# Two-layer hybrid trunk: forgetting attention, gated linear recurrence, convolutional FFN

A Trainium2 kernel in raw Bass, and a series of changes to it. Each change is traced through the code, then its result is given.

SP streams weight units into four `stage` slots, Pool splits each unit into `w_hi` and `w_lo`, and the tensor engine forms each product with a weight unit from three matmuls of high and low parts into eight PSUM banks. The vector and scalar engines carry the residual stream `x` (KT = 8 tiles) through residual sums, two layer norms per layer, a convolutional feed-forward block and a sigmoid gate on an embedding. Layer 0 mixes tokens by attention with forget rows, layer 1 by a gated linear recurrence. The engines are ordered by counting semaphores: `unit_split` and `unit_used` for weight slots, `tile_read` for banks, `x_hi_ready` and `x_lo_ready` for operand tiles, and `gated` and `emb_added` for the gate. Several of these open with a credit for buffers that start free, and SP finally stores the eight tiles of `x`.

## The inputs

The reference program's inputs, by name, type and shape:

~~~text
x: float32 [1, 512, 1024]
p: float32 [2, 1, 512, 256]
a_w_in: float32 [1, 1024, 3088]
a_b_f: float32 [1, 16]
a_w_out: float32 [1, 1024, 1024]
b_w_in: float32 [1, 1024, 2048]
b_conv_w: float32 [1, 4, 1024]
b_conv_b: float32 [1, 1024]
b_w_a: float32 [1, 8, 128, 128]
b_b_a: float32 [1, 8, 128]
b_w_i: float32 [1, 8, 128, 128]
b_b_i: float32 [1, 8, 128]
b_lam: float32 [1, 1024]
b_w_out: float32 [1, 1024, 1024]
f_w_up: float32 [2, 1024, 5632]
f_conv_w: float32 [2, 3, 5632]
f_conv_b: float32 [2, 5632]
f_w_down: float32 [2, 2816, 1024]
ln1_g: float32 [2, 1024]
ln1_b: float32 [2, 1024]
ln2_g: float32 [2, 1024]
ln2_b: float32 [2, 1024]
ple_w: float32 [2, 256, 1024]
ple_gate_w: float32 [2, 1024, 1024]
ple_gate_b: float32 [2, 1024]
~~~

## The kernel

This version passes the check below. Parts that the changes do not touch are left out, as marked.

~~~python
from contextlib import ExitStack
import concourse.bass as bass
from concourse import mybir
F32 = mybir.dt.float32
F32R = mybir.dt.float32r
BF16 = mybir.dt.bfloat16
ALU = mybir.AluOpType
ACT = mybir.ActivationFunctionType
AX_X = mybir.AxisListType.X
P = 128
SEQ = 512
D_MODEL = 1024
DEPTH = 2
HEADS = 16
HEAD_DIM = D_MODEL // HEADS
D_FF = 2816
D_PLE = 256
CONV_F = 3
CONV_B = 4
LN_EPS = 1e-5
ALPHA = (2.0 * DEPTH) ** 0.25
KT = D_MODEL // P
FT = D_FF // P
PAIRS = HEADS // 2
PLE_TILES = D_PLE // P
QT = SEQ // P
UNIT = KT * P
OUT_TOGETHER = 5
SHIFT_TILES = 3
SLOTS = 4
TURN_AT = 2
FIRST_AT = (1, 1, 4, 5, 6)
SECOND_AT = (0, 1, 3, 4, 5)
GATES_AT = (1, 4)
PARTS_AT = 4
PLE_AT = (1, 3)
EMB_READ = (0, 3, 5, 6, 7, 8, 8, 8, 8, 8)
MASKED = -3.0e38
LOG1P_TERMS = [1.0 / (2 * n + 1) for n in range(9)]
COLS = {}
def _columns():
    at = 0
    for layer in range(DEPTH):
        for name, n in (("ln1_g", KT), ("ln1_b", KT), ("ln2_g", KT), ("ln2_b", KT), ("gate_b", KT),
                        ("conv", 2 * FT * (CONV_F + 1))):
            COLS[name, layer] = at
            at += n
    for name, n in (("rg_conv", KT * (CONV_B + 1)), ("rg_ba", KT), ("rg_bi", KT), ("rg_lam", KT)):
        COLS[name] = at
        at += n
    return at
N_COLS = _columns()
class Phase:
    def __init__(self, slots, iters, widths, first, filled, lead):
        self.slots, self.iters, self.widths, self.first, self.filled, self.lead = (
            slots, iters, widths, first, filled, lead)
    def unit(self, i, r):
        return i * len(self.slots) + (self.first + r)
    def fills(self, i, r):
        s = self.slots[r]
        return i * self.slots.count(s) + (self.filled[s] + self.slots[:r + 1].count(s))
    def slot_free(self, i, r):
        return i * len(self.slots) + (self.first + r + 1 + SLOTS - self.lead[r])
    def done(self, i, r):
        return i * len(self.slots) + (self.first + r + 1 + SLOTS)
# ... lines 66 to 87 left out
def hybrid_trunk_kernel(nc, xT, pT, w_square, w_down, w_forget, b_forget, w_lru, columns, outT):
    phases = plan()
    with ExitStack() as ctx:
        def sem(name):
            return ctx.enter_context(nc.semaphore(name))
        start = (nc.sbuf_base + 63) // 64 * 64
        size = 207 * 1024
        ctx.enter_context(nc.sbuf_tensor("arena", [P, size // 4], F32))
# ... lines 96 to 176 left out
        banks = [ctx.enter_context(nc.psum_tensor(f"bank{n}", [P, SEQ], F32)) for n in range(8)]
        c_dram = nc.dram_tensor("forget_rows", (HEADS, 2, SEQ), F32, kind="Internal").ap()
        unit_loaded = [sem(f"unit_loaded{s}") for s in range(SLOTS)]
        unit_split = sem("unit_split")
        unit_used = sem("unit_used")
        x_loaded = [sem(f"x_loaded{n}") for n in range(KT // 2)]
        fg_w_loaded, cols_loaded = sem("fg_w_loaded"), sem("cols_loaded")
        consts_set = sem("consts_set")
        x_hi_ready, x_lo_ready = sem("x_hi_ready"), sem("x_lo_ready")
        mix_hi_ready, mix_lo_ready = sem("mix_hi_ready"), sem("mix_lo_ready")
        fg_done, fg_chan, fg_turned, fg_abs, fg_exp, fg_steps, fg_summed, fg_rows = (
            sem(n) for n in ("fg_done", "fg_chan", "fg_turned", "fg_abs", "fg_exp", "fg_steps", "fg_summed",
                             "fg_rows"))
        fg_stored, row_loaded = sem("fg_stored"), sem("row_loaded")
        q_read, q_ready, kv_read, k_ready = sem("q_read"), sem("q_ready"), sem("kv_read"), sem("k_ready")
        vt_done, vt_read = sem("vt_done"), sem("vt_read")
        s_done, max_ready, exp_ready, probs_ready = (sem("s_done"), sem("max_ready"), sem("exp_ready"),
                                                     sem("probs_ready"))
        pt_done, pt_read, pv_done = sem("pt_done"), sem("pt_read"), sem("pv_done")
        o_read = sem("o_read")
        tile_read = {n: sem(f"{n}_read") for n in phases if n not in ("qkv", "rgx", "rgg")}
        part_sum, shift_done, shift_ready, parts_ready, sum_ready, mean_done, var_done, var_ready = (
            sem(n) for n in ("part_sum", "shift_done", "shift_ready", "parts_ready", "sum_ready", "mean_done",
                             "var_done", "var_ready"))
        dev_ready, diag_ready, spread_done, scaled = (
            sem(n) for n in ("dev_ready", "diag_ready", "spread_done", "scaled"))
        dist_ready, square_done = sem("dist_ready"), sem("square_done")
        conv_first, conv_done, gelu_done, h_ready, h_hi_ready, h_lo_ready = (
            sem(n) for n in ("conv_first", "conv_done", "gelu_done", "h_ready", "h_hi_ready", "h_lo_ready"))
        p_loaded, p_hi_ready, p_lo_ready, gated, emb_added = (
            sem(n) for n in ("p_loaded", "p_hi_ready", "p_lo_ready", "gated", "emb_added"))
        lru_w_loaded = sem("lru_w_loaded")
        lam_exp, lam_abs = sem("lam_exp"), sem("lam_abs")
        rg_first, rg_conv, rg_gates, rg_sig, rg_input, rg_sqrt, rg_state, rg_gelu, rg_y = (
            sem(n) for n in ("rg_first", "rg_conv", "rg_gates", "rg_sig", "rg_input", "rg_sqrt", "rg_state",
                             "rg_gelu", "rg_y"))
        emb_done = sem("emb_done")
        stored = sem("stored")
        block = ctx.enter_context(nc.Block())
        def unit_start(widths, r):
            return sum(widths[:r % 3])
        def one(t, m):
            return t[:, m, :] if isinstance(m, int) else t[:, bass.ds(m, 1), :].rearrange("p a n -> p (a n)")
        def next_tiles(r):
            return ((), (0,), (1,), (2, 3))[r]
        @block.sync
        def _(sp):
            for n in range(KT // 4):
                sp.dma_start(x[:, 2 * n:2 * n + 2, :], xT[:, 2 * n:2 * n + 2, :]).then_inc(x_loaded[n], 16)
            square_first = [0]
            for name, ph in phases.items():
                base = square_first[0]
                n = len(ph.slots)
                with sp.Fori(0, ph.iters) as i:
                    for r, s in enumerate(ph.slots):
                        sp.wait_ge(unit_split, ph.slot_free(i, r))
                        w = ph.widths[r]
                        if name.startswith("down"):
                            c = unit_start(ph.widths, r)
                            src = w_down[bass.ds(i * (n // 3) + (int(name[-1]) * KT + r // 3), 1), :, c:c + w]
                        elif name in ("rgx", "rgg"):
                            at_unit = base + (r // 2) * 4 + r % 2 + (2 if name == "rgg" else 0)
                            src = w_square[bass.ds(i * 2 * n + at_unit, 1), :, :]
                        else:
                            src = w_square[bass.ds(i * n + (base + r), 1), :, :]
                        sp.dma_start(stage[:, s, 0:w],
                                     src.rearrange("a p n -> (a p) n")).then_inc(unit_loaded[s], 16)
                if name == "gate0":
                    sp.wait_ge(unit_used, phases["down0"].done(KT // 2 - 1, 5))
                    sp.dma_start(w_ai[:], w_lru.rearrange("m p n -> p m n")).then_inc(lru_w_loaded, 16)
                if name == "rgg":
                    square_first[0] += 2 * ph.iters * n
                elif name != "rgx" and not name.startswith("down"):
                    square_first[0] += ph.iters * n
            for m in range(KT):
                sp.wait_ge(emb_added, 4 + KT + m + 1)
                sp.dma_start(outT[m], x[:, m, :]).then_inc(stored, 16)
            sp.wait_ge(stored, 16 * KT)
        @block.gpsimd
        def _(pool):
            pool.sem_inc(unit_split, SLOTS)
            pool.memset(waiter[:], 0.0)
            pool.memset(shift_of[:], 1.0 / (SHIFT_TILES * P))
            pool.memset(mean_of[:], 1.0 / D_MODEL)
            pool.memset(less_shift[:], -1.0 / P)
            pool.memset(ident[:], 1.0)
            pool.memset(ident_bf[:], 1.0)
            pool.memset(mask_bf[:], 0.0)
            pool.memset(up_to[:], 1.0)
            pool.drain()
            pool.memset(q_a[HEAD_DIM:HEAD_DIM + 2, :, :].bitcast(F32), 1.0)
            pool.drain()
            for m in (ident, ident_bf):
                pool.affine_select(out=m[:], in_=m[:], compare_op=ALU.is_equal, fill=0.0, base=0,
                                   pattern=[[-1, P]], channel_multiplier=1)
            pool.affine_select(out=up_to[:, 0:P], in_=up_to[:, 0:P], compare_op=ALU.is_ge, fill=0.0, base=0,
                               pattern=[[1, P]], channel_multiplier=-1)
            pool.affine_select(out=mask_bf[:], in_=mask_bf[:], compare_op=ALU.is_ge, fill=MASKED, base=0,
                               pattern=[[-1, P]], channel_multiplier=1)
            pool.drain()
            pool.sem_inc(consts_set, 1)
            for ph in phases.values():
                with pool.Fori(0, ph.iters) as i:
                    for r, s in enumerate(ph.slots):
                        w = ph.widths[r]
                        pool.wait_ge(unit_loaded[s], ph.fills(i, r) * 16)
                        pool.wait_ge(unit_used, ph.slot_free(i, r))
                        pool.tensor_tensor(waiter[:], waiter[:], waiter[:], ALU.mult)
                        pool.drain()
                        pool.tensor_scalar(w_hi[:, s, 0:w], stage[:, s, 0:w], 1.0, 0.0, ALU.mult, ALU.add)
                        pool.drain()
                        pool.tensor_tensor(w_lo[:, s, 0:w], stage[:, s, 0:w], w_hi[:, s, 0:w].bitcast(F32),
                                           ALU.subtract).then_inc(unit_split, 1)
        @block.tensor
        def _(pe):
            pe.sem_inc(unit_used, SLOTS)
            def unit_ready(ph, i, r):
                pe.wait_ge(unit_split, ph.done(i, r))
            def three(out, s, c, m_hi, m_lo, first, last):
                pe.matmul(out, w_hi[:, s, c:c + P], m_hi, start=first, stop=False)
                pe.matmul(out, w_hi[:, s, c:c + P], m_lo, start=False, stop=False)
                return pe.matmul(out, w_lo[:, s, c:c + P], m_hi, start=False, stop=last)
            def whole_tile(ph, i, r, bank, hi, lo, beside={}):
                unit_ready(ph, i, r)
                for k in range(KT):
                    if k - 1 in beside:
                        beside[k - 1]()
                    mm = three(banks[bank][:], ph.slots[r], k * P, hi[:, k, :], lo[:, k, :], k == 0, k == KT - 1)
                mm.then_inc(unit_used, 1)
            def norm_shift(n):
                pe.wait_ge(part_sum, n + 1)
                pe.matmul(banks[6][:], shift_of[:], part_total[:], start=True, stop=True).then_inc(shift_done, 1)
            def token_sums(c, src, weights, start, stop):
                for t in range(QT):
                    mm = pe.matmul(banks[6][:, c + t:c + t + 1], src[:, t * P:(t + 1) * P], weights,
                                   start=start and t == 0, stop=stop, skip_group_check=True)
                return mm
            def norm_parts(n, step):
                if step == 0:
# ... lines 316 to 322 left out
            def norm_sums(n):
                pe.wait_ge(sum_ready, n + 1)
                pe.matmul(banks[7][:], mean_of[:], x[:, KT - 1, :], start=False, stop=True).then_inc(mean_done, 1)
                token_sums(0, x[:, KT - 1, :], mean_of[:, 0:1], False, True)
                pe.wait_ge(square_done, (n + 1) * KT)
                token_sums(QT, dist[:, (KT - 1) % 2, :], mean_of[:, 0:1], False, True).then_inc(var_done, 1)
            def norm_spread(n):
                for t in range(QT):
                    pe.wait_ge(diag_ready, n * QT + t + 1)
                    mm = pe.matmul(banks[6][:, t * P:(t + 1) * P], mean_of[:], dist[:, 0, t * P:(t + 1) * P],
                                   start=True, stop=True, skip_group_check=True)
                mm.then_inc(spread_done, 1)
# ... lines 335 to 340 left out
            def turn_forget():
                pe.wait_ge(consts_set, 1)
                pe.wait_ge(fg_chan, 1)
                for t in range(QT):
                    mm = pe.transpose(banks[6][:, t * HEADS:(t + 1) * HEADS], z_chan[:, t * P:(t + 1) * P],
                                      ident[0:HEADS, 0:HEADS])
                mm.then_inc(fg_turned, 1)
# ... lines 348 to 355 left out
            S_AT = [(3, 384), (4, 0), (3, 0), (2, 0)]
            def project(j, r, bank, beside={}):
                whole_tile(qkv, j, r, bank, x_hi, x_lo, beside)
# ... lines 359 to 374 left out
            PT_AT = [(5, 0), (6, 0), (5, 0), (5, 256)]
# ... lines 376 to 397 left out
            def turn_values(j):
                pe.wait_ge(kv_read, j * 2 + 2)
                pe.wait_ge(o_read, j + 1)
                for t in range(QT):
                    mm = pe.transpose(banks[7][:, t * P:(t + 1) * P], v_chan[:, t * P:(t + 1) * P], ident[:])
                mm.then_inc(vt_done, 1)
            def head(j, h, at):
# ... lines 405 to 410 left out
                return {k: (lambda todo=todo: [step() for step in todo]) for k, todo in beside.items()}
            pe.wait_ge(x_lo_ready, KT)
            project(0, 0, 0, {1: turn_forget})
            project(0, 1, 1, {3: sum_forget})
# ... lines 415 to 424 left out
            EARLY_OUT = [(k, r) for r in range(3) for k in range(KT - 1)]
# ... lines 426 to 441 left out
            def square_phase(name, hi, lo, hi_ready, lo_ready, count, together, wide, between=None,
# ... lines 443 to 449 left out
                for k, r, part in steps:
                    if (k, r) in started:
                        continue
                    if k == 0 and part == high:
                        unit_ready(ph, 0, r)
                        pe.wait_ge(tile_read[name], r + 1)
                        if bank_free is not None:
                            bank_free(r)
                    if (k, part) not in waited:
                        waited.add((k, part))
                        pe.wait_ge(hi_ready if part == high else lo_ready, count + k + 1)
                    s, c = ph.slots[r], k * P
                    if part == high:
# ... lines 463 to 470 left out
                with pe.Fori(1, ph.iters) as i:
                    for r in range(4):
                        pe.wait_ge(tile_read[name], i * 4 + (r + 1))
                        whole_tile(ph, i, r, r, hi, lo, beside_last if r == 3 else {})
            def down_tile(name, layer, i, half, beside={}):
                ph = phases[name]
                pe.wait_ge(tile_read[name], i * 2 + (half + 1))
                k = 0
                for part in range(3):
# ... lines 480 to 490 left out
            def down_rounds(name, layer, a, b):
                with pe.Fori(a, b) as i:
                    for half in range(2):
                        down_tile(name, layer, i, half)
            def ple_tiles(name, layer, a, b):
                ph = phases[name]
                for m in range(a, b):
                    r, c = m // 4, m % 4
                    if c == 0:
                        unit_ready(ph, 0, r)
                    pe.wait_ge(p_lo_ready, (layer + 1) * 2)
                    if m >= 4:
                        pe.wait_ge(tile_read[name], m - 3)
                    for k in range(PLE_TILES):
                        mm = three(banks[2 + m % 4][:], ph.slots[r], (c * 2 + k) * P, p_hi[:, k, :], p_lo[:, k, :],
# ... lines 506 to 510 left out
                if b == KT:
                    pe.wait_ge(tile_read[name], KT - 2)
            def rest_of_layer(layer):
                square_phase(f"out{layer}", mix_hi, mix_lo, mix_hi_ready, mix_lo_ready, layer * KT,
                             OUT_TOGETHER, 4, lambda: norm_shift(2 * layer),
                             rg_bank_free if layer else None, () if layer else EARLY_OUT,
                             {PARTS_AT + step: (lambda step=step: norm_parts(2 * layer, step)) for step in range(3)})
                norm_sums(2 * layer)
                norm_spread(2 * layer)
                square_phase(f"up{layer}", x_hi, x_lo, x_hi_ready, x_lo_ready, (layer * 3 + 1) * KT, KT, 3)
                pe.wait_ge(tile_read[f"up{layer}"], 4 + 2 * FT - 2)
                down_rounds(f"down{layer}", layer, 0, KT // 4)
                norm_shift(2 * layer + 1)
                down_rounds(f"down{layer}", layer, KT // 4, KT // 2 - 1)
                down_tile(f"down{layer}", layer, KT // 2 - 1, 0)
                down_tile(f"down{layer}", layer, KT // 2 - 1, 1,
                          {2 * KT - 4 + 2 * step: (lambda step=step: norm_parts(2 * layer + 1, step))
                           for step in range(3)})
                ple_tiles(f"ple{layer}", layer, 0, PLE_AT[0])
                norm_sums(2 * layer + 1)
                ple_tiles(f"ple{layer}", layer, PLE_AT[0], PLE_AT[1])
                norm_spread(2 * layer + 1)
                ple_tiles(f"ple{layer}", layer, PLE_AT[1], KT)
                square_phase(f"gate{layer}", x_hi, x_lo, x_hi_ready, x_lo_ready, (layer * 3 + 2) * KT, KT, 3)
            def rg_bank_free(r):
                pe.wait_ge(mix_lo_ready, KT + r + 1)
# ... lines 537 to 546 left out
            def rg_tile(name, m, bank, beside={}):
                whole_tile(phases[name], m // 4, m % 4, bank, next_hi, next_lo, beside)
            pe.wait_ge(tile_read["gate0"], 4 + KT)
            pe.wait_ge(x_lo_ready, 3 * KT + 1)
            rg_tile("rgx", 0, 0, {k: (lambda k=k: pe.wait_ge(x_lo_ready, 3 * KT + k + 2)) for k in range(KT - 1)})
            rg_tile("rgx", 1, 1)
            pe.wait_ge(lru_w_loaded, 16)
# ... lines 554 to 562 left out
            for m in range(2, KT):
                if m < 6:
                    pe.wait_ge(rg_sig, KT - 1 if m < 4 else KT)
                    pe.wait_ge(rg_input, KT - 1 if m < 4 else KT)
                else:
                    pe.wait_ge(rg_state, m + 1)
# ... lines 569 to 571 left out
        def _(dve):
# ... lines 573 to 588 left out
            def norm_tile(n, m):
                xm = x[:, m, :]
                dve.tensor_tensor(dist[:, m % 2, :], xm, shift[:], ALU.subtract).then_inc(dist_ready, 1)
            def layer_norm(n, layer, g):
                def center(m):
                    dve.tensor_tensor(x[:, m, :], x[:, m, :], banks[7][:], ALU.subtract)
                dve.wait_ge(mean_done, n + 1)
                center(0)
                center(1)
                dve.wait_ge(var_done, n + 1)
                dve.tensor_copy(norm_stat[:, 0:QT], banks[6][:, 0:QT])
                dve.drain()
                dve.tensor_tensor(norm_stat[:, 0:QT], banks[6][:, 0:QT], norm_stat[:, 0:QT], ALU.mult)
                dve.drain()
                dve.tensor_tensor(norm_stat[:, QT:2 * QT], banks[6][:, QT:2 * QT], norm_stat[:, 0:QT],
                                  ALU.subtract).then_inc(var_ready, 1)
                dve.wait_ge(dev_ready, n + 1)
                dve.reciprocal(norm_stat[:, 0:QT], norm_stat[:, QT:2 * QT])
                dve.drain()
                for t in range(QT):
                    dve.tensor_scalar(dist[:, 0, t * P:(t + 1) * P], ident[:], norm_stat[:, t:t + 1],
                                      float(D_MODEL), ALU.mult, ALU.mult).then_inc(diag_ready, 1)
                center(2)
                center(3)
                dve.drain()
                dve.wait_ge(spread_done, n + 1)
                for m in range(KT + 1):
                    if m < KT:
                        c = COLS[g, layer] + m
                        dve.scalar_tensor_tensor(x[:, m, :], x[:, m, :], cols[:, c:c + 1], banks[6][:],
                                                 ALU.mult, ALU.mult).then_inc(scaled, 1)
                    if m > 0:
                        dve.wait_ge(x_hi_ready, (x_round[0] * KT) + m)
                        dve.tensor_tensor(x_lo[:, m - 1, :], x[:, m - 1, :], x_hi[:, m - 1, :].bitcast(F32),
                                          ALU.subtract).then_inc(x_lo_ready, 1)
                    if m + 4 < KT:
                        center(m + 4)
                    dve.drain()
                x_round[0] += 1
            x_round = [0]
            def residual_phase(name, n, per_round, units):
                ph = phases[name]
                def residual(i, r, add_from, add_to):
                    dve.wait_ge(unit_used, ph.done(i, (r + 1) * units - 1))
                    xm = x[:, bass.ds(i * per_round + r, 1), :].rearrange("p a n -> p (a n)") \
                        if not isinstance(i, int) else x[:, i * per_round + r, :]
                    dve.scalar_tensor_tensor(xm, xm, ALPHA, banks[r][:], ALU.mult,
                                             ALU.add).then_inc(tile_read[name], 1)
                    dve.drain()
                    if add_from is not None:
                        dve.tensor_tensor(add_to, add_from, xm, ALU.add)
                def add_square(m, first):
                    dve.wait_ge(square_done, n * KT + m + 1)
                    if first:
                        dve.tensor_copy(squares[:], dist[:, 0, :])
                    else:
                        dve.tensor_tensor(squares[:], squares[:], dist[:, m % 2, :], ALU.add)
                    dve.drain()
                tiles = [(m // per_round, m % per_round) for m in range(KT)]
                residual(*tiles[0], None, None)
                residual(*tiles[1], x[:, 0, :], part_total[:])
                residual(*tiles[2], part_total[:], part_total[:])
                dve.drain()
                dve.sem_inc(part_sum, 1)
                residual(*tiles[3], part_total[:], total[:])
                dve.wait_ge(shift_ready, n + 1)
                for m in range(KT):
                    if m == KT - 1:
                        add_square(m - 1, False)
                        dve.sem_inc(parts_ready, 1)
                        residual(*tiles[m], None, None)
                        dve.sem_inc(sum_ready, 1)
                    elif m >= 4:
                        residual(*tiles[m], total[:], total[:])
                    norm_tile(n, m)
                    if 0 < m < KT - 1:
                        add_square(m - 1, m == 1)
            for m in range(KT):
                dve.wait_ge(x_hi_ready, m + 1)
                dve.tensor_tensor(x_lo[:, m, :], x[:, m, :], x_hi[:, m, :].bitcast(F32),
                                  ALU.subtract).then_inc(x_lo_ready, 1)
            x_round[0] = 1
            dve.wait_ge(fg_done, 1)
            dve.tensor_scalar(z_chan[:], banks[5][0:HEADS, :], bf[:, 0:1], None, ALU.add).then_inc(fg_chan, 1)
            z, e, r0, r1, acc, minus_log = (fg[:, n, :] for n in range(6))
            dve.wait_ge(fg_turned, 1)
# ... lines 675 to 680 left out
            dve.drain()
            dve.scalar_tensor_tensor(minus_log, acc, 2.0, z, ALU.mult, ALU.add).then_inc(fg_steps, 1)
            lz, le, l0, l1, l2 = (lam4[:, n, :] for n in range(5))
            c = COLS["rg_lam"]
# ... lines 685 to 712 left out
            def maxima(j, h):
                dve.wait_ge(s_done, j * 2 + (h + 1))
                for t, (bank, c) in ((3, (2, 0)), (2, (3, 0)), (0, (3, 384)), (1, (4, 0))):
                    mx = dve.tensor_reduce(stat[:, h, t:t + 1], banks[bank][:, c:c + (t + 1) * P], AX_X, ALU.max,
                                           negate=True)
                    mx.then_inc(max_ready, 1)
# ... lines 719 to 741 left out
            dve.tensor_tensor(c_rows[:, 1, :], banks[7][0:HEADS, :], c_rows[:, 0, :].bitcast(F32),
                              ALU.subtract).then_inc(fg_rows, 1)
            keys_low(0)
            dve.wait_ge(lam_exp, 1)
# ... lines 746 to 765 left out
            def conv_ffn(layer):
                name = f"up{layer}"
                base = COLS["conv", layer]
                with dve.Fori(0, FT // 2) as i:
                    for half in range(2):
                        for part in (1, 0):
                            r = half * 2 + part
                            c = (i * 4 + r) * (CONV_F + 1) + base
                            t = tmp[:, r, :]
                            dve.wait_ge(conv_first, layer * 2 * FT + i * 4 + (half * 2 + (2 - part)))
                            dve.scalar_tensor_tensor(t[:, 1:SEQ], banks[r][:, 0:SEQ - 1], cols[:, bass.ds(c + 1, 1)],
                                                     t[:, 1:SEQ], ALU.mult, ALU.add)
                            dve.drain()
                            dve.scalar_tensor_tensor(t[:, 2:SEQ], banks[r][:, 0:SEQ - 2], cols[:, bass.ds(c, 1)],
                                                     t[:, 2:SEQ], ALU.mult, ALU.add).then_inc(conv_done, 1)
                            dve.wait_ge(conv_done, layer * 2 * FT + i * 4 + (half * 2 + (2 - part)))
                        dve.sem_inc(tile_read[name], 2)
                        n = layer * FT + i * 2 + (half + 1)
                        dve.wait_ge(gelu_done, n)
                        dve.tensor_tensor(tmp[:, half * 2, :], tmp[:, half * 2, :], tmp[:, half * 2 + 1, :],
                                          ALU.mult).then_inc(h_ready, 1)
                        dve.wait_ge(h_hi_ready, n)
                        lo = h_lo[:, bass.ds(i * 2 + half, 1), :].rearrange("p a n -> p (a n)")
                        hi = h_hi[:, bass.ds(i * 2 + half, 1), :].rearrange("p a n -> p (a n)")
                        dve.tensor_tensor(lo, tmp[:, half * 2, :], hi.bitcast(F32), ALU.subtract)\
                            .then_inc(h_lo_ready, 1)
            def embed(layer):
                for k in range(PLE_TILES):
                    dve.wait_ge(p_hi_ready, layer * 2 + k + 1)
                    dve.tensor_tensor(p_lo[:, k, :], p_in[:, k, :], p_hi[:, k, :].bitcast(F32),
                                      ALU.subtract).then_inc(p_lo_ready, 1)
            def gate(layer):
                last = layer == DEPTH - 1
                with dve.Fori(0, 2) as i:
                    for r in range(4):
                        m = i * 4 + r
                        xm = x[:, bass.ds(m, 1), :].rearrange("p a n -> p (a n)")
                        dve.wait_ge(gated, i * 4 + (layer * KT + r + 1))
                        dve.tensor_tensor(tmp[:, r, :], tmp[:, r, :],
                                          emb[:, bass.ds(m, 1), :].rearrange("p a n -> p (a n)"), ALU.mult)
                        dve.drain()
                        dve.tensor_tensor(xm, xm, tmp[:, r, :], ALU.add).then_inc(emb_added, 1)
                        dve.drain()
                        if not last:
                            for m in next_tiles(r):
                                dve.wait_ge(x_hi_ready, i * 4 + (x_round[0] * KT + m + 1))
                                dve.tensor_tensor(one(next_lo, i * 4 + m), one(x, i * 4 + m),
                                                  one(next_hi, i * 4 + m).bitcast(F32),
                                                  ALU.subtract).then_inc(x_lo_ready, 1)
                x_round[0] += not last
            def rest_of_layer(layer):
                residual_phase(f"out{layer}", 2 * layer, 4, 1)
                dve.sem_inc(tile_read[f"up{layer}"], 4)
                layer_norm(2 * layer, layer, "ln1_g")
                dve.sem_inc(tile_read[f"down{layer}"], 2)
                conv_ffn(layer)
                embed(layer)
                residual_phase(f"down{layer}", 2 * layer + 1, 2, 3)
                layer_norm(2 * layer + 1, layer, "ln2_g")
                gate(layer)
            dve.sem_inc(h_lo_ready, 2)
            dve.sem_inc(emb_added, 4)
            for layer in range(DEPTH):
                dve.sem_inc(tile_read[f"out{layer}"], 4)
            rest_of_layer(0)
            def rg_convolve(m):
                c = m * (CONV_B + 1) + COLS["rg_conv"]
                dve.wait_ge(rg_first, m + 1)
                for lag in range(1, CONV_B):
                    dve.scalar_tensor_tensor(conv_x[:, m % 4, lag:SEQ], banks[m % 2][:, 0:SEQ - lag],
                                             cols[:, c + CONV_B - 1 - lag:c + CONV_B - lag],
                                             conv_x[:, m % 4, lag:SEQ], ALU.mult, ALU.add)
                    dve.drain()
                dve.sem_inc(rg_conv, 1)
            def rg_gated_input(m):
                dve.wait_ge(rg_sig, m + 1)
                dve.tensor_tensor(drive[:, m % 2, :], banks[3 + 2 * (m % 2)][:], conv_x[:, m % 4, :],
                                  ALU.mult).then_inc(rg_input, 1)
            def rg_scan(m):
                dve.wait_ge(rg_sqrt, m + 1)
                half_t = banks[6 + m % 2][:]
                dve.scalar_tensor_tensor(half_t, decay[:, m % 2, :], 1.0, half_t, ALU.add, ALU.mult)
                dve.drain()
                dve.tensor_tensor(half_t, half_t, drive[:, m % 2, :], ALU.mult)
                dve.drain()
                dve.tensor_tensor_scan(state[:, m, :], decay[:, m % 2, :], half_t, 0.0, ALU.mult,
                                       ALU.add).then_inc(rg_state, 1)
            def rg_output(m):
                dve.wait_ge(rg_gelu, m + 1)
                dve.wait_ge(rg_state, m + 1)
                dve.tensor_tensor(banks[m][:], state[:, m, :], banks[m][:], ALU.mult).then_inc(rg_y, 1)
            def rg_low(m):
                dve.wait_ge(mix_hi_ready, m + 1 + KT)
                dve.tensor_tensor(mix_lo[:, m, :], banks[m][:], mix_hi[:, m, :].bitcast(F32),
                                  ALU.subtract).then_inc(mix_lo_ready, 1)
            for m in range(4):
                rg_convolve(m)
# ... lines 863 to 889 left out
        def _(act):
            def norm_squares(n):
                act.wait_ge(shift_done, n + 1)
                act.copy(shift[:], banks[6][:]).then_inc(shift_ready, 1)
                for m in range(KT):
                    act.wait_ge(dist_ready, n * KT + m + 1)
                    act.activation(dist[:, m % 2, :], dist[:, m % 2, :], ACT.Square).then_inc(square_done, 1)
            def layer_norm(n, layer, b, beside=None):
                act.wait_ge(var_ready, n + 1)
                act.activation(norm_stat[:, QT:2 * QT], norm_stat[:, QT:2 * QT], ACT.Sqrt,
                               bias=LN_EPS).then_inc(dev_ready, 1)
                if beside is not None:
                    beside(-1)
                for m in range(KT):
                    c = COLS[b, layer] + m
                    act.wait_ge(scaled, n * KT + m + 1)
                    act.activation(x_hi[:, m, :], x[:, m, :], ACT.Identity, bias=cols[:, c:c + 1])
                    act.activation(x[:, m, :], x[:, m, :], ACT.Identity,
                                   bias=cols[:, c:c + 1]).then_inc(x_hi_ready, 1)
                    if beside is not None:
                        beside(m)
# ... lines 911 to 915 left out
            for m in range(KT):
                if m % 2 == 0:
                    act.wait_ge(x_loaded[m // 2], 16)
                act.copy(x_hi[:, m, :], x[:, m, :]).then_inc(x_hi_ready, 1)
            act.wait_ge(fg_abs, 1)
            act.activation(fg[:, 1, :], fg[:, 1, :], ACT.Exp, scale=-1.0).then_inc(fg_exp, 1)
# ... lines 922 to 939 left out
            def values(j, turned):
                act.wait_ge(unit_used, phases["qkv"].done(j, 2))
                if turned:
                    act.wait_ge(vt_done, j)
                act.copy(v_chan[:], banks[0][:]).then_inc(kv_read, 1)
            def token_values(j):
                act.wait_ge(vt_done, j + 1)
                act.copy(v_tok[:].rearrange("p t c -> p (t c)"), banks[7][:]).then_inc(vt_read, 1)
            def exponentials(j, h, weighed):
                if weighed:
                    act.wait_ge(pt_done, j * 6 - (3 - h * 3))
                for n, (t, (bank, c)) in enumerate(((3, (2, 0)), (2, (3, 0)), (0, (3, 384)), (1, (4, 0)))):
                    act.wait_ge(max_ready, j * 8 + (h * 4 + max(n + 1, 3 if n in (1, 2) else 0)))
                    a0, w = t * (t + 1) // 2 * P, (t + 1) * P
                    act.activation(probs[:, h, a0:a0 + w], banks[bank][:, c:c + w], ACT.Exp,
# ... lines 955 to 957 left out
            def turned_probs(j, h, weighed):
                for step, (bank, a0, w) in enumerate(((5, 0, 512), (6, 512, 384), (5, 896, 384))):
                    act.wait_ge(pt_done, j * 6 + (h * 3 + step + 1))
                    if step == 0 and weighed:
                        act.wait_ge(pv_done, j * 2 + h)
                    act.copy(probs_t[:, a0:a0 + w], banks[bank][:, 0:w]).then_inc(pt_read, 1)
            def outputs(j):
                act.wait_ge(pv_done, j * 2 + 2)
                act.copy(mix_hi[:, bass.ds(j, 1), :].rearrange("p a n -> p (a n)"), banks[7][:])\
                    .then_inc(mix_hi_ready, 1)
# ... lines 968 to 986 left out
            def conv_ffn(layer):
                name = f"up{layer}"
                base = COLS["conv", layer]
                with act.Fori(0, FT // 2) as i:
                    for half in range(2):
                        act.wait_ge(unit_used, phases[name].done(i, half * 2 + 1))
                        act.wait_ge(h_lo_ready, i * 2 + (layer * FT + half + 1))
                        for part in (1, 0):
                            r = half * 2 + part
                            c = (i * 4 + r) * (CONV_F + 1) + base
                            act.activation(tmp[:, r, :], banks[r][:], ACT.Identity, bias=cols[:, bass.ds(c + 3, 1)],
                                           scale=cols[:, bass.ds(c + 2, 1)]).then_inc(conv_first, 1)
                        act.wait_ge(conv_done, i * 4 + (layer * 2 * FT + half * 2 + 1))
                        act.activation(tmp[:, half * 2 + 1, :], tmp[:, half * 2 + 1, :],
                                       ACT.Gelu_apprx_tanh).then_inc(gelu_done, 1)
                        act.wait_ge(h_ready, i * 2 + (layer * FT + half + 1))
                        act.copy(h_hi[:, bass.ds(i * 2 + half, 1), :].rearrange("p a n -> p (a n)"),
                                 tmp[:, half * 2, :]).then_inc(h_hi_ready, 1)
            def embedding_input(layer):
                act.wait_ge(unit_used, phases[f"up{layer}"].done(2 * FT // 4 - 1, 3))
                act.wait_ge(h_lo_ready, layer * FT + 2 + FT)
                act.dma_start(p_in[:], pT[layer]).then_inc(p_loaded, 16)
                act.wait_ge(p_loaded, 16 * (layer + 1))
                for k in range(PLE_TILES):
                    act.copy(p_hi[:, k, :], p_in[:, k, :]).then_inc(p_hi_ready, 1)
            def embedding(layer, a, b):
                for m in range(a, b):
                    act.wait_ge(emb_done, layer * KT + m + 1)
                    act.copy(emb[:, m, :], banks[2 + m % 4][:]).then_inc(tile_read[f"ple{layer}"], 1)
            def gate(layer):
                name = f"gate{layer}"
                with act.Fori(0, 2) as i:
                    for r in range(4):
                        act.wait_ge(unit_used, phases[name].done(i, r))
                        act.wait_ge(emb_added, i * 4 + (layer * KT + r + 1))
                        act.activation(tmp[:, r, :], banks[r][:], ACT.Sigmoid,
                                       bias=cols[:, bass.ds(i * 4 + (COLS["gate_b", layer] + r), 1)])\
                            .then_inc(gated, 1)
                        act.drain()
                        act.sem_inc(tile_read[name], 1)
                        if layer < DEPTH - 1:
                            for m in next_tiles(r):
                                act.wait_ge(emb_added, i * 4 + (4 + layer * KT + m + 1))
                                act.copy(one(next_hi, i * 4 + m), one(x, i * 4 + m)).then_inc(x_hi_ready, 1)
            def rest_of_layer(layer):
                norm_squares(2 * layer)
                layer_norm(2 * layer, layer, "ln1_b")
                conv_ffn(layer)
                embedding_input(layer)
                norm_squares(2 * layer + 1)
                act.sem_inc(tile_read[f"gate{layer}"], 4)
                layer_norm(2 * layer + 1, layer, "ln2_b",
                           lambda m: embedding(layer, EMB_READ[m + 1], EMB_READ[m + 2]))
                gate(layer)
            rest_of_layer(0)
            act.wait_ge(lam_abs, 2)
            def rg_conv_first(m):
                c = m * (CONV_B + 1) + COLS["rg_conv"]
                act.wait_ge(unit_used, phases["rgx"].done(m // 4, m % 4))
                if m >= 4:
                    act.wait_ge(rg_input, m - 3)
                act.activation(conv_x[:, m % 4, :], banks[m % 2][:], ACT.Identity,
# ... lines 1049 to 1069 left out
            def rg_gelu_of(m):
                act.wait_ge(unit_used, phases["rgg"].done(m // 4, m % 4))
                act.activation(banks[m][:], banks[m][:], ACT.Gelu_apprx_tanh).then_inc(rg_gelu, 1)
            def rg_high(m):
                act.wait_ge(rg_y, m + 1)
                act.copy(mix_hi[:, m, :], banks[m][:]).then_inc(mix_hi_ready, 1)
            for m in range(4):
                rg_conv_first(m)
# ... lines 1078 to 1091 left out
def _tiles(w):
    k, n = w.shape[0] // P, w.shape[1] // P
    return w.reshape(k, P, n, P).transpose(2, 1, 0, 3).reshape(n, P, k * P)
def _per_channel(v):
    return v.reshape(-1, P).T
def kernel(**inputs):
# ... lines 1098 to 1104 left out
    def rest(layer):
        up = _tiles(g["f_w_up"][layer])
        out = [up[half * FT + j] for j in range(FT) for half in range(2)]
        ple = _tiles(g["ple_w"][layer])
        out += [np.concatenate([ple[4 * n + c] for c in range(4)], axis=1) for n in range(2)]
        return out + list(_tiles(g["ple_gate_w"][layer]))
# ... lines 1111 to 1137 left out
    ins = [nc.dram_tensor(n, a.shape, F32, kind="ExternalInput").ap() for n, a in arrays.items()]
    out = nc.dram_tensor("outT", (KT, P, SEQ), F32, kind="ExternalOutput").ap()
# ... lines 1140 to 1143 left out
~~~

## The check

Each version is built for the chip and then run in the instruction-level simulator with its race detector on. The run must end, and the outputs must be finite and agree with the reference within bounds. A version can fail by a data race (a PSUM bank conflict among them), a semaphore race, a deadlock, NaN or inf, wrong values, a read of memory that it has not written, or a refusal by the build. The simulator fills memory that was never written with NaN and refuses most reads of bytes that still belong to an earlier tile.

## Change 1, to the kernel above

~~~diff
--- before.py
+++ after.py
@@ -795,6 +795,7 @@
                     dve.tensor_tensor(p_lo[:, k, :], p_in[:, k, :], p_hi[:, k, :].bitcast(F32),
                                       ALU.subtract).then_inc(p_lo_ready, 1)
             def gate(layer):
+                name = f"gate{layer}"
                 last = layer == DEPTH - 1
                 with dve.Fori(0, 2) as i:
                     for r in range(4):
@@ -824,7 +825,6 @@
                 layer_norm(2 * layer + 1, layer, "ln2_g")
                 gate(layer)
             dve.sem_inc(h_lo_ready, 2)
-            dve.sem_inc(emb_added, 4)
             for layer in range(DEPTH):
                 dve.sem_inc(tile_read[f"out{layer}"], 4)
             rest_of_layer(0)
~~~

The change defines `name` in the vector engine's `gate` and removes the opening `dve.sem_inc(emb_added, 4)`, leaving every wait on `emb_added` as it was. Two things are to be checked: whether the first `act.wait_ge(emb_added, ...)` before the Sigmoid can be met by increments that do not themselves wait for `gated`, and whether the final `sp.wait_ge(emb_added, 4 + KT + m + 1)` stays within the total that `emb_added` reaches.

With the credit gone, the printed increment of `emb_added` is `dve.tensor_tensor(xm, xm, tmp[:, r, :], ALU.add).then_inc(emb_added, 1)`. On the vector queue it stands behind `dve.wait_ge(gated, i * 4 + (layer * KT + r + 1))`, and `gated` is raised by the Sigmoid. At layer 0, i = 0, r = 0 the scalar engine stops in front of that Sigmoid, needing `emb_added` at 1 while it is 0. The vector engine needs `gated` at 1 while it is 0. Each waits for an instruction that lies behind the other's wait.

The rest stops with them. `tile_read["gate0"]` holds only its 4 opening counts, so PE halts at i = 1, r = 0, which asks for 5. Then `unit_used` stops rising, Pool halts, and SP halts on `unit_split`.

At the second place, two gates give 2 * 8 = 16, while `4 + KT + m + 1` asks for 17 to 20 at m = 4 to 7. That is a second fault, but SP reaches that loop only after every weight load, and the circle closes in layer 0. The new `name` is read by nothing in this `gate`.

Verdict: it deadlocks.

Result: the version deadlocked.

~~~text
DeadlockException: Deadlock detected!
simulate(): machine quiescent with 6 timeline(s) still parked — deadlock:
  Core 0: ACT waits for DVE, DVE waits for ACT.
  The program has branches, so an instruction said to be still to come may never run.
  Core 0: ACT is stuck at I-7468 (FusedRegOps, just before kernel.py:1022): emb_added (Sem175) is 0 and must be >= 1. DVE I-5541 (TensorTensor, kernel.py:808) would add 1, but comes 4 instructions after I-7426, where DVE is stuck; 7 more instructions would add to it.
  Core 0: DVE is stuck at I-7426 (FusedRegOps, just before kernel.py:805): gated (Sem174) is 0 and must be >= 1. ACT I-6766 (Activation, kernel.py:1022) would add 1, but comes 2 instructions after I-7468, where ACT is stuck; 7 more instructions would add to it.
[cut]
~~~

## Change 2, to the kernel above

~~~diff
--- before.py
+++ after.py
@@ -249,7 +249,7 @@
                 elif name != "rgx" and not name.startswith("down"):
                     square_first[0] += ph.iters * n
             for m in range(KT):
-                sp.wait_ge(emb_added, 4 + KT + m + 1)
+                sp.wait_ge(emb_added, KT + m + 1)
                 sp.dma_start(outT[m], x[:, m, :]).then_inc(stored, 16)
             sp.wait_ge(stored, 16 * KT)
         @block.gpsimd
~~~

The change lowers the threshold of the output loop's wait on `emb_added` from `4 + KT + m + 1` to `KT + m + 1`. Two things are to be checked: whether `emb_added` reaches `KT + m + 1` only after layer 1's `gate` has added into `x[:, m, :]`, and whether every increment of `emb_added`, `dve.sem_inc(emb_added, 4)` included, is accounted for in that threshold.

`emb_added` opens at 4, and each `gate` adds 8, one per tile, so it stands at 12 when layer 0's gate is done and at 20 at the end. Layer 1's add into `x[:, m, :]` is the one that brings it to 4 + 8 + m + 1, which is 13 to 20. The loop now asks for `KT + m + 1`, which is 9 to 16. For m = 0 to 3 the thresholds 9 to 12 are all met by layer 0's adds.

The four counts missing from the threshold are those of `dve.sem_inc(emb_added, 4)`. SP's other waits ahead of the loop are on `unit_split` and, once after `gate0`, on `unit_used`, which count weight units and not tiles of `x`.

So for m = 1 the wait asks for 10, long reached, while layer 1's final add on that tile is count 14. The DMA may read `x[:, 1, :]` while layer 1's second `layer_norm` on the scalar engine is still to finish `act.activation(x[:, m, :], x[:, m, :], ACT.Identity, ...)` for m = 1. No line orders that write before this read.

Verdict: it fails with a data race.

Result: the version failed with a data race.

~~~text
RaceCondition: Single-core race (core 0)
READ(x_49) without proper synchronization with prior op WRITE(x_49) which is Activation instruction #559, but this READ is only synchronized with Activation instructions through #556. The current op is SDMA packets on HWDGE queue of SP (qSPDynamicHW) engines 0,1,2,3,4,5,6,7,8,9,10,11,12,13,14,15 (#216 on engine 0).
Prior Instruction I-7190 : ACT Activation out=[dt.float32@x_49_set+512:[[4096, 128], [1, 512]]] in=[dt.float32@x_49_set+512:[[4096, 128], [1, 512]], dt.float32@cols_55_set+241:[[496, 128], [1, 1]], 1, 0] func=ActivationFunctionType.Identity  update:S[x_hi_ready]++1
[cut]
~~~

## Change 3, to the kernel above

~~~diff
--- before.py
+++ after.py
@@ -217,8 +217,6 @@
             return sum(widths[:r % 3])
         def one(t, m):
             return t[:, m, :] if isinstance(m, int) else t[:, bass.ds(m, 1), :].rearrange("p a n -> p (a n)")
-        def next_tiles(r):
-            return ((), (0,), (1,), (2, 3))[r]
         @block.sync
         def _(sp):
             for n in range(KT // 4):
@@ -249,7 +247,7 @@
                 elif name != "rgx" and not name.startswith("down"):
                     square_first[0] += ph.iters * n
             for m in range(KT):
-                sp.wait_ge(emb_added, 4 + KT + m + 1)
+                sp.wait_ge(emb_added, KT + m + 1)
                 sp.dma_start(outT[m], x[:, m, :]).then_inc(stored, 16)
             sp.wait_ge(stored, 16 * KT)
         @block.gpsimd
@@ -795,23 +793,25 @@
                     dve.tensor_tensor(p_lo[:, k, :], p_in[:, k, :], p_hi[:, k, :].bitcast(F32),
                                       ALU.subtract).then_inc(p_lo_ready, 1)
             def gate(layer):
+                name = f"gate{layer}"
                 last = layer == DEPTH - 1
                 with dve.Fori(0, 2) as i:
                     for r in range(4):
                         m = i * 4 + r
                         xm = x[:, bass.ds(m, 1), :].rearrange("p a n -> p (a n)")
+                        gate_bank = banks[r][:]
                         dve.wait_ge(gated, i * 4 + (layer * KT + r + 1))
-                        dve.tensor_tensor(tmp[:, r, :], tmp[:, r, :],
+                        dve.tensor_tensor(gate_bank, gate_bank,
                                           emb[:, bass.ds(m, 1), :].rearrange("p a n -> p (a n)"), ALU.mult)
                         dve.drain()
-                        dve.tensor_tensor(xm, xm, tmp[:, r, :], ALU.add).then_inc(emb_added, 1)
+                        dve.tensor_tensor(xm if last else gate_bank, gate_bank, xm, ALU.add).then_inc(emb_added, 1)
+                        if not last:
+                            dve.wait_ge(x_hi_ready, i * 4 + (x_round[0] * KT + r + 1))
+                            dve.tensor_tensor(one(next_lo, m), gate_bank, one(next_hi, m).bitcast(F32),
+                                              ALU.subtract).then_inc(x_lo_ready, 1)
                         dve.drain()
-                        if not last:
-                            for m in next_tiles(r):
-                                dve.wait_ge(x_hi_ready, i * 4 + (x_round[0] * KT + m + 1))
-                                dve.tensor_tensor(one(next_lo, i * 4 + m), one(x, i * 4 + m),
-                                                  one(next_hi, i * 4 + m).bitcast(F32),
-                                                  ALU.subtract).then_inc(x_lo_ready, 1)
+                        if last:
+                            dve.sem_inc(tile_read[name], 1)
                 x_round[0] += not last
             def rest_of_layer(layer):
                 residual_phase(f"out{layer}", 2 * layer, 4, 1)
@@ -824,7 +824,6 @@
                 layer_norm(2 * layer + 1, layer, "ln2_g")
                 gate(layer)
             dve.sem_inc(h_lo_ready, 2)
-            dve.sem_inc(emb_added, 4)
             for layer in range(DEPTH):
                 dve.sem_inc(tile_read[f"out{layer}"], 4)
             rest_of_layer(0)
@@ -1018,16 +1017,14 @@
                 with act.Fori(0, 2) as i:
                     for r in range(4):
                         act.wait_ge(unit_used, phases[name].done(i, r))
-                        act.wait_ge(emb_added, i * 4 + (layer * KT + r + 1))
-                        act.activation(tmp[:, r, :], banks[r][:], ACT.Sigmoid,
+                        act.activation(banks[r][:], banks[r][:], ACT.Sigmoid,
                                        bias=cols[:, bass.ds(i * 4 + (COLS["gate_b", layer] + r), 1)])\
                             .then_inc(gated, 1)
-                        act.drain()
-                        act.sem_inc(tile_read[name], 1)
                         if layer < DEPTH - 1:
-                            for m in next_tiles(r):
-                                act.wait_ge(emb_added, i * 4 + (4 + layer * KT + m + 1))
-                                act.copy(one(next_hi, i * 4 + m), one(x, i * 4 + m)).then_inc(x_hi_ready, 1)
+                            act.wait_ge(emb_added, i * 4 + (layer * KT + r + 1))
+                            act.copy(one(next_hi, i * 4 + r), banks[r][:]).then_inc(x_hi_ready, 1)
+                            act.wait_ge(x_lo_ready, i * 4 + (3 * KT + r + 1))
+                            act.copy(one(x, i * 4 + r), banks[r][:]).then_inc(tile_read[name], 1)
             def rest_of_layer(layer):
                 norm_squares(2 * layer)
                 layer_norm(2 * layer, layer, "ln1_b")
~~~

The change computes the gate in `banks[r]` instead of `tmp`, has the scalar engine copy layer 0's result to `next_hi` and `x`, and drops the opening credit of `emb_added`. Two things are to be checked: whether `tile_read[name]` frees `banks[r]` only after its last reader in both layers, and whether the waits on `emb_added`, `x_hi_ready` and `x_lo_ready` match their counts without a cycle.

In layer 0 `banks[r]` passes through the Sigmoid (`gated`), the multiply and add in place (`emb_added`), the copy to `next_hi` (`x_hi_ready`), the subtraction into `next_lo` (`x_lo_ready`) and the copy to `x`. Each change of engine waits on the count in brackets, and a `dve.drain()` parts multiply from add. The last reader, the copy to `x`, carries the increment of `tile_read[name]`. In layer 1 the add into `xm` reads last, and a drain precedes `dve.sem_inc(tile_read[name], 1)`. Four opening counts plus 8 make 12: PE's tile 4 + r waits for 4 + r + 1, and `rgx` waits for `4 + KT`, so layer 1's products follow every copy into `x`.

Before gate 0, `x_hi_ready` and `x_lo_ready` stand at 24, and `x_round[0]` is 3, so their waits run 25 to 32. Those on `emb_added` run 1 to 8. Each names an earlier step of its own tile. The Sigmoid's own wait is on PE, and for i = 1 PE waits on a weight unit and on the tile four earlier, so no circle forms. `emb_added` ends at 16; layer 1's adds into `x` supply 9 to 16, exactly `KT + m + 1`.

Verdict: it passes the check.

Result: the version passed the check.

## Change 4, on top of change 3

~~~diff
--- before.py
+++ after.py
@@ -824,6 +824,7 @@
                 layer_norm(2 * layer + 1, layer, "ln2_g")
                 gate(layer)
             dve.sem_inc(h_lo_ready, 2)
+            dve.sem_inc(emb_added, 4)
             for layer in range(DEPTH):
                 dve.sem_inc(tile_read[f"out{layer}"], 4)
             rest_of_layer(0)
~~~

The change restores `dve.sem_inc(emb_added, 4)` before the layers run, with the waits on `emb_added` left as they are. Two things are to be checked: whether the scalar engine's copy of `banks[r]` into `next_hi` still starts only after the vector engine's add into that bank, and whether `sp.wait_ge(emb_added, KT + m + 1)` still holds each store until `x[:, m, :]` is final.

In layer 0 the scalar engine issues the Sigmoid in place on `banks[r]`, then `act.wait_ge(emb_added, i * 4 + (layer * KT + r + 1))`, then `act.copy(one(next_hi, i * 4 + r), banks[r][:])`. For i = 0 the thresholds are 1 to 4. With 4 counts given before the layers run, all four are met before the vector engine has added anything.

At r = 0 the copy therefore follows the Sigmoid with only a wait that is already met between them. The `gated` that the Sigmoid raises is awaited by the vector engine only, so no wait orders this read of `banks[0]` behind that write. The Trainium skill's page "VectorE: DVE Perf Modes" reports that AWS's compiler treats a read after a write on one engine as needing a semaphore. The add need not be in the bank either, so `next_hi` can take the wrong value.

At the second place, `KT + m + 1` is 9 to 12 for m = 0 to 3, and 4 + 8 = 12 is reached by the end of layer 0. Those stores are no longer held for layer 1. This second fault lies behind all weight loads, far after the first gate tile.

Verdict: it fails with a data race.

Result: the version failed with a data race.

~~~text
RaceCondition: Single-core race (core 0)
READ(bank0) without proper synchronization with prior op WRITE(bank0) which is Activation instruction #344, but this READ is only synchronized with Activation instructions through #343.
Prior Instruction I-6768 : ACT Activation out=[dt.float32@bank0_set:[[512, 128], [1, 512]]] in=[dt.float32@bank0_set:[[512, 128], [1, 512]], dt.float32@cols_55_set:R[Activation_tmp_6766][[496, 128], [1, 1]], 1, 0] func=ActivationFunctionType.Sigmoid  update:S[gated]++1
Current Instruction I-6772 : ACT TensorCopy out=[dt.float32r@next_hi_99_set:R[Activation_tmp_6777][[4096, 128], [1, 512]]] in=[dt.float32@bank0_set:[[512, 128], [1, 512]]]  update:S[x_hi_ready]++1
~~~

## Change 5, on top of change 3

~~~diff
--- before.py
+++ after.py
@@ -28,6 +28,7 @@
 OUT_TOGETHER = 5
 SHIFT_TILES = 3
 SLOTS = 4
+PIECES = 4
 TURN_AT = 2
 FIRST_AT = (1, 1, 4, 5, 6)
 SECOND_AT = (0, 1, 3, 4, 5)
@@ -283,8 +284,11 @@
                         pool.drain()
                         pool.tensor_scalar(w_hi[:, s, 0:w], stage[:, s, 0:w], 1.0, 0.0, ALU.mult, ALU.add)
                         pool.drain()
-                        pool.tensor_tensor(w_lo[:, s, 0:w], stage[:, s, 0:w], w_hi[:, s, 0:w].bitcast(F32),
-                                           ALU.subtract).then_inc(unit_split, 1)
+                        for c in range(0, w, w // PIECES):
+                            to = slice(c, c + w // PIECES)
+                            low = pool.tensor_tensor(w_lo[:, s, to], stage[:, s, to], w_hi[:, s, to].bitcast(F32),
+                                                     ALU.subtract)
+                        low.then_inc(unit_split, 1)
         @block.tensor
         def _(pe):
             pe.sem_inc(unit_used, SLOTS)
~~~

The change splits the Pool subtraction that writes `w_lo` into `PIECES` column slices, with only the last one incrementing `unit_split`. Two things are to be checked: whether the last slice's increment of `unit_split` implies that all earlier slices have finished reading `stage` and writing `w_lo`, and whether steps of `w // PIECES` cover columns `0:w` exactly for every width in `ph.widths`.

Each slice reads `stage[:, s, to]` and `w_hi[:, s, to]` and writes `w_lo[:, s, to]`. The slices cover disjoint columns, so none reads what another writes, and the `pool.drain()` above them completes `w_hi`. The Trainium skill's page "GPSIMD Engine Reference" says that a Q7 core serves the same 16 partitions of every instruction and begins the next one when its share of the last is finished. It also says that an instruction completes when all eight cores are done and the writes have landed.

After the loop `low` names the fourth slice. Its completion therefore means that every core has finished the first three, both their reads of `stage` and their writes of `w_lo`. `unit_split` still rises by 1 per unit, so PE's `unit_ready` and SP's `slot_free` thresholds keep their meaning.

Units hold whole tiles of P = 128 columns, since `three` takes `c:c + P`. With w = 128q the step `w // PIECES` is 32q, and `range` yields 0, 32q, 64q and 96q, the last slice ending at w. For `UNIT` = 1024 that is four slices of 256, with no gap and no overrun.

Verdict: it passes the check.

Result: the version passed the check.

## Change 6, on top of change 5

~~~diff
--- before.py
+++ after.py
@@ -828,6 +828,7 @@
                 layer_norm(2 * layer + 1, layer, "ln2_g")
                 gate(layer)
             dve.sem_inc(h_lo_ready, 2)
+            dve.sem_inc(emb_added, 4)
             for layer in range(DEPTH):
                 dve.sem_inc(tile_read[f"out{layer}"], 4)
             rest_of_layer(0)
~~~

The change adds `dve.sem_inc(emb_added, 4)` before the layers run and leaves the waits on `emb_added` and the sliced `w_lo` subtraction untouched. Two things are to be checked: whether `act.wait_ge(emb_added, ...)` still holds the copy of `banks[r]` into `next_hi` until the add into that bank is done, and whether `sp.wait_ge(emb_added, KT + m + 1)` still holds each store until `x[:, m, :]` is final.

The vector engine's add on `gate_bank` in layer 0 raises `emb_added` by 1 per tile, and the scalar engine asks for `i * 4 + (layer * KT + r + 1)`, which is 1 to 8 over the eight tiles. Starting from 0, count t + 1 would be the add of tile t. Starting from 4, count t + 1 is reached when tile t - 4 is added, and tiles 0 to 3 need no add at all.

So at i = 0, r = 0 the wait is already met when the queue reaches it. `act.copy(one(next_hi, i * 4 + r), banks[r][:])` then reads `banks[0]` behind the in-place Sigmoid, whose completion only `gated` reports, and only the vector engine waits on `gated`. The read is unordered against the Sigmoid's write, and nothing holds it behind the multiply and the add. Pool's slices write `w_lo` and touch no bank.

At the second place, the count is 12 after layer 0, and `KT + m + 1` is at most 12 for m = 0 to 3. Those stores lose their hold on layer 1, a second fault. SP comes to them only after its weight loads, so gate tile 0 breaks first.

Verdict: it fails with a data race.

Result: the version failed with a data race.

~~~text
RaceCondition: Single-core race (core 0)
READ(bank0) without proper synchronization with prior op WRITE(bank0) which is Activation instruction #344, but this READ is only synchronized with Activation instructions through #343.
Prior Instruction I-6921 : ACT Activation out=[dt.float32@bank0_set:[[512, 128], [1, 512]]] in=[dt.float32@bank0_set:[[512, 128], [1, 512]], dt.float32@cols_55_set:R[Activation_tmp_6919][[496, 128], [1, 1]], 1, 0] func=ActivationFunctionType.Sigmoid  update:S[gated]++1
Current Instruction I-6925 : ACT TensorCopy out=[dt.float32r@next_hi_99_set:R[Activation_tmp_6930][[4096, 128], [1, 512]]] in=[dt.float32@bank0_set:[[512, 128], [1, 512]]]  update:S[x_hi_ready]++1
~~~
